# A change to a kernel

A Trainium2 kernel in raw Bass. Each change is traced through the code before it is run; then its result is given, and at the end why.

## The inputs

From the reference program:

~~~python
D_MODEL = 1024
BATCH = 1
SEQ = 256
DEPTH = 4
N_MIXERS = 3
FOX_HEADS = 16
FOX_HEAD_DIM = D_MODEL // FOX_HEADS
Q_BLOCK = 128
S5_GROUP = 16
S5_GROUPS = D_MODEL // S5_GROUP
S5_STATE = 64
SCAN_CHUNK = 128
POOL_WINDOWS = (2, 4, 8, 16)
POOL_GROUP = D_MODEL // len(POOL_WINDOWS)
D_FF = ((8 * D_MODEL + 3 * 256 - 1) // (3 * 256)) * 256
DN_ALPHA = (2.0 * DEPTH) ** 0.25
DN_BETA = (8.0 * DEPTH) ** -0.25
LN_EPS = 1e-5
N_FOX = (DEPTH + 2) // 3
N_S5 = (DEPTH + 1) // 3
N_POOL = DEPTH // 3
kernel_name = "fox_s5_pool_interleaved_deepnorm"
_drawn_inputs = setup_inputs
def setup_inputs(seed: int = 0) -> dict:
    key = jax.random.key(seed)
    ks = jax.random.split(key, 32)
    f32 = jnp.float32
    def nrm(k, shape, sc):
        return jax.random.normal(k, shape, f32) * sc
    d = D_MODEL
    a_im_base = math.pi * jnp.arange(S5_STATE, dtype=f32)
    return {
        "x": nrm(ks[0], (BATCH, SEQ, d), 1.0),
        "ln_g": 1.0 + nrm(ks[1], (DEPTH, 2, d), 0.02),
        "ln_b": nrm(ks[2], (DEPTH, 2, d), 0.02),
        "fox_w_qkv": nrm(ks[3], (N_FOX, d, 3 * d), d ** -0.5),
        "fox_w_f": nrm(ks[4], (N_FOX, d, FOX_HEADS), 0.1 * d ** -0.5),
        "fox_b_f": jax.random.uniform(ks[5], (N_FOX, FOX_HEADS), f32, 1.0, 6.0),
        "fox_w_o": nrm(ks[6], (N_FOX, d, d), DN_BETA * d ** -0.5),
        "s5_w_in": nrm(ks[7], (N_S5, d, d), d ** -0.5),
        "s5_a_re": -0.5 + nrm(ks[8], (N_S5, S5_GROUPS, S5_STATE), 0.01),
        "s5_a_im": a_im_base + nrm(ks[9], (N_S5, S5_GROUPS, S5_STATE), 0.01),
        "s5_log_dt": jax.random.uniform(ks[10], (N_S5, S5_GROUPS), f32, math.log(1e-3), math.log(1e-1)),
        "s5_b_re": nrm(ks[11], (N_S5, S5_GROUPS, S5_STATE, S5_GROUP), (2 * S5_GROUP) ** -0.5),
        "s5_b_im": nrm(ks[12], (N_S5, S5_GROUPS, S5_STATE, S5_GROUP), (2 * S5_GROUP) ** -0.5),
        "s5_c_re": nrm(ks[13], (N_S5, S5_GROUPS, S5_GROUP, S5_STATE), S5_STATE ** -0.5),
        "s5_c_im": nrm(ks[14], (N_S5, S5_GROUPS, S5_GROUP, S5_STATE), S5_STATE ** -0.5),
        "s5_d": nrm(ks[15], (N_S5, d), 1.0),
        "s5_w_glu": nrm(ks[16], (N_S5, d, 2 * d), DN_BETA * d ** -0.5),
        "s5_b_glu": nrm(ks[17], (N_S5, 2 * d), 0.02),
        "pool_w_in": nrm(ks[18], (N_POOL, d, d), d ** -0.5),
        "pool_w_grp": nrm(ks[19], (N_POOL, len(POOL_WINDOWS), POOL_GROUP, POOL_GROUP), POOL_GROUP ** -0.5),
        "pool_scale": 1.0 + nrm(ks[20], (N_POOL, d), 0.02),
        "pool_w_out": nrm(ks[21], (N_POOL, d, d), DN_BETA * d ** -0.5),
        "ffn_w1": nrm(ks[22], (DEPTH, d, D_FF), d ** -0.5),
        "ffn_w3": nrm(ks[23], (DEPTH, d, D_FF), d ** -0.5),
        "ffn_w2": nrm(ks[24], (DEPTH, D_FF, d), DN_BETA * D_FF ** -0.5),
    }
def setup_inputs(seed=0):
    import zlib
    import numpy as np
    out = dict(_drawn_inputs(seed))
    spreads = {}
    factors = {'fox_w_f': 37.087,
     's5_a_re': 64.0,
     's5_a_im': 64.0,
     's5_log_dt': 64.0,
     's5_b_re': 64.0,
     's5_b_im': 64.0,
     's5_c_re': 64.0,
     's5_c_im': 64.0,
     's5_b_glu': 28.294,
     'pool_scale': 76.324}
    for name, (base, spread) in spreads.items():
        noise = np.random.default_rng([zlib.crc32(name.encode()), seed]).standard_normal(out[name].shape)
        drawn = base * np.exp(spread * noise) if base else spread * noise
        out[name] = __import__('jax').numpy.asarray(drawn.astype(out[name].dtype))
    for name, factor in factors.items():
        out[name] = (out[name] * factor).astype(out[name].dtype)
    return out
~~~

## The kernel

This version passes the check below. Parts that the changes do not touch are left out, as marked.

~~~python
from contextlib import ExitStack
import numpy as np
import concourse.bass as bass
from concourse import mybir
F32 = mybir.dt.float32
F32R = mybir.dt.float32r
I32 = mybir.dt.int32
ALU = mybir.AluOpType
ACT = mybir.ActivationFunctionType
AX_X = mybir.AxisListType.X
P = 128
SEQ = 256
D = 1024
KC = D // P
TM = SEQ // P
HALF = 512
DEPTH = 4
D_FF = 2816
FCH = D_FF // P
HEADS, HD = 16, 64
PAIRS = HEADS // 2
GROUPS, GC, ST = 64, 16, 64
STEP = P // GC
NBLK = SEQ // STEP
WINDOWS = (2, 4, 8, 16)
ALPHA = (2.0 * DEPTH) ** 0.25
LN_EPS = 1e-5
NEG = -1.0e30
RAW = 6
SPL = 3
T_FOX = KC + 2 * PAIRS + KC
T_S5 = KC + 2 * KC
T_POOL = KC + 2 + KC
T_FFN = 3 * FCH
MIXERS = ("fox", "s5", "pool", "fox")
MIX_TILES = {"fox": T_FOX, "s5": T_S5, "pool": T_POOL}
C_ID = 0
C_PERM = C_ID + P
C_MASK = C_PERM + P
C_HOT = C_MASK + 2 * P
C_SGN = C_HOT + HEADS
C_NSGN = C_SGN + 1
C_EPS = C_NSGN + 1
C_ID16 = C_EPS + 1
C_INV = C_ID16 + GC
C_N = C_INV + 4 * 16
EXP_C = [1 / 5040, 1 / 720, 1 / 120, 1 / 24, 1 / 6, 0.5]
LN2_HI, LN2_LO = 0.693145751953125, 1.42860677e-06
TWO_PI = (6.28125, 0.0019350051879882812, 3.019916e-07)
MAGIC = 12582912.0
# ... lines 51 to 65 left out
def build(nc, t, layers=DEPTH, last_ffn=True):
# ... lines 67 to 73 left out
    with ExitStack() as ctx:
        def sb(name, shape, dt=F32):
            return ctx.enter_context(nc.sbuf_tensor(name, shape, dt))
        def sem(name):
            return ctx.enter_context(nc.semaphore(name))
        bank = [ctx.enter_context(nc.psum_tensor(f"bank{i}", [P, HALF], F32)) for i in range(8)]
# ... lines 80 to 96 left out
        slot = [sb(f"slot{i}", [P, 2 * D]) for i in range(5)]
# ... lines 98 to 103 left out
        pscale = sb("pscale", [P, KC])
        mag8 = sb("mag8", [P, GROUPS])
        turn = sb("turn", [P, GROUPS])
        def overlay(*specs):
            with ExitStack() as inner:
                return [inner.enter_context(nc.sbuf_tensor(n, s, d)) for n, s, d in specs]
        KQ = HD + HEADS
        ohi, olo = overlay(("ohi", [P, KC, SEQ], F32R), ("olo", [P, KC, SEQ], F32R))
        cosT, sinT = overlay(("cosT", [P, GROUPS, NBLK], F32), ("sinT", [P, GROUPS, NBLK], F32))
        sb("held", [P, 2 * KC * SEQ])
        qa, ka, vt, sc, pT, zg, ones = overlay(
            ("qa", [KQ, HEADS, SEQ], F32), ("ka", [KQ, HEADS, SEQ], F32), ("vt", [P, TM, D], F32),
            ("sc", [P, 2, 3 * P], F32), ("pT", [P, 2, 3 * P], F32), ("zg", [HEADS, 4, SEQ], F32), ("ones", [HEADS, SEQ], F32))
        BT = sb("BT", [P, GROUPS, P])
        CT = sb("CT", [P, GROUPS, STEP, GC])
        ones_row = CT[0:1, 0, :, :].rearrange("p d c -> p (d c)")
        bglu = BT[0:1, 0:16, :].rearrange("p g n -> p (g n)")
        res = slot[0][:, :].rearrange("p (m d) -> p m d", m=TM)
# ... lines 122 to 135 left out
        h_ready, hhi_ready, hlo_ready = sem("h_ready"), sem("hhi_ready"), sem("hlo_ready")
        dve_own, act_own, pool_own = sem("dve_own"), sem("act_own"), sem("pool_own")
        stored = sem("stored")
        gate_ps, gate_z, gate_l, ka_rows, qa_rows = sem("gate_ps"), sem("gate_z"), sem("gate_l"), sem("ka_rows"), sem("qa_rows")
        v_sb, q_sb, k_sb = sem("v_sb"), sem("q_sb"), sem("k_sb")
        s_ps, s_sb, e_sb, p_sb = sem("s_ps"), sem("s_sb"), sem("e_sb"), sem("p_sb")
        pT_ps, pT_sb, o_ps, ohi_sb, olo_sb = sem("pT_ps"), sem("pT_sb"), sem("o_ps"), sem("ohi_sb"), sem("olo_sb")
        prm_act, prm_dve = sem("prm_act"), sem("prm_dve")
        lam_ready = sem("lam_ready")
        wb_ps, bt_sb, bt_sb2, m_ps, m_sb, m_sb2, m_d, m_st, zero_st, tables = (
            sem(n) for n in ("wb_ps", "bt_sb", "bt_sb2", "m_ps", "m_sb", "m_sb2", "m_d", "m_st", "zero_st", "tables"))
        ug_sb = sem("ug_sb")
        tp_ld = [sem(f"tp_ld{j}") for j in range(4)]
        u_sb, u2_ld, uT_ps, uT_sb = sem("u_sb"), sem("u2_ld"), sem("uT_ps"), sem("uT_sb")
        st_ps, st_sb, sw_ps, rot_sb, g_sb, gw_ps, hs_sb = (sem(n) for n in ("st_ps", "st_sb", "sw_ps", "rot_sb", "g_sb", "gw_ps", "hs_sb"))
        y_ps, y_sb, yt_ld, yT_ps, yhi_sb, ylo_sb = (sem(n) for n in ("y_ps", "y_sb", "yt_ld", "yT_ps", "yhi_sb", "ylo_sb"))
        glu_ps, sig_sb = sem("glu_ps"), sem("sig_sb")
        pads_zero = sem("pads_zero")
        pu_sb, pm_sb, phi_sb, plo_sb = sem("pu_sb"), sem("pm_sb"), sem("phi_sb"), sem("plo_sb")
        pg_ps, zhi_sb, zlo_sb = sem("pg_ps"), sem("zhi_sb"), sem("zlo_sb")
        ident = cst[:, C_ID:C_ID + P]
        sgn = cst[:, C_SGN:C_SGN + 1]
        nsgn = cst[:, C_NSGN:C_NSGN + 1]
        def g3(s, a=0, n=GROUPS, w=NBLK):
            return slot[s][:, a:a + n * w].rearrange("p (g n) -> p g n", g=n)
        u_tm = slot[0][:, :].rearrange("p (m d) -> p m d", m=TM)
        U2 = slot[4][:, :].rearrange("p (s c) -> p s c", s=STEP)
        Msb = slot[2][:, :].rearrange("p (g n) -> p g n", g=16)
        U2s = slot[4][:, :].rearrange("p (s g c) -> p g s c", s=STEP, g=16)
        Ug = slot[0][:, :].rearrange("p (g s c) -> p g s c", g=16, s=STEP)
        Ust, Ssb, rot = g3(2), g3(3), g3(4)
        BA, BB = (slot[1][:, i * D:(i + 1) * D].rearrange("p (g c) -> p g c", g=GROUPS) for i in range(2))
        CA, CB = (slot[3][:, i * D:(i + 1) * D].rearrange("p (g c) -> p g c", g=GROUPS) for i in range(2))
        y_tm = slot[4][:, :].rearrange("p (m d) -> p m d", m=TM)
        PADT = 16
        ub = [slot[1][:, i * 272:(i + 1) * 272] for i in range(6)]
        FIRST = [(cst[:, :], t["consts"]), (ln_col[:, :, :, :], t["ln_col"]), (wf[:, :, :, :], t["wf"]), (bf[:, :], t["bf"]),
                 (prm[:, :, :], t["s5_prm"])]
        LATER = [(dcol[:, :], t["s5_dcol"]), (slot[1][:, :], t["s5_B"]), (slot[3][:, :], t["s5_C"]),
                 (pscale[:, :], t["pool_scale"])]
        ctx.enter_context(nc.allow_low_precision(reason="float32r halves of float32 values"))
        block = ctx.enter_context(nc.Block())
        @block.sync
        def _(sp):
            sp.dma_start(x_tm[:, :, :], t["x"].rearrange("(m p) d -> p m d", m=TM)).then_inc(x_landed, 16)
            for dst, src in FIRST:
                sp.dma_start(dst, src).then_inc(small_landed, 16)
            for c in range(RAW):
                sp.dma_start(raw[:, c, :], t["w"][c]).then_inc(raw_landed[c], 16)
            for dst, src in LATER:
                sp.dma_start(dst, src).then_inc(later_landed, 16)
            rounds = n_tiles // RAW
            with sp.Fori(1, rounds) as i:
                for c in range(RAW):
                    sp.wait_ge(w_lo, RAW * i + (c + 1 - RAW))
                    sp.dma_start(raw[:, c, :], t["w"][RAW * i + c]).then_inc(raw_landed[c], 16)
            for c in range(n_tiles - rounds * RAW):
                sp.wait_ge(w_lo, RAW * (rounds - 1) + c + 1)
                sp.dma_start(raw[:, c, :], t["w"][RAW * rounds + c]).then_inc(raw_landed[c], 16)
        @block.gpsimd
        def _(pool):
# ... lines 197 to 204 left out
            def step(ins):
                own[0] += 1
                ins.then_inc(pool_own, 1)
                pool.wait_ge(pool_own, own[0])
            TT = nc.gpsimd.tensor_tensor
            TS = nc.gpsimd.tensor_scalar
            def cmul(yr, yi, ar, ai, br, bi, t1, t2):
                step(TT(t1, ar, br, ALU.mult))
                step(TT(t2, ai, bi, ALU.mult))
                step(TT(yr, t1, t2, ALU.subtract))
                step(TT(t1, ar, bi, ALU.mult))
                step(TT(t2, ai, br, ALU.mult))
                step(TT(yi, t1, t2, ALU.add))
            def s5_parameters():
                G = GROUPS
                def r(i, n=1):
                    return slot[0][:, i * G:(i + n) * G]
# ... lines 222 to 230 left out
                for k in (1, 2, 4):
                    bc = lambda v: v[:, k - 1:k, :].to_broadcast([P, k, G])
                    cmul(pr[:, k:2 * k, :], pi[:, k:2 * k, :], pr[:, 0:k, :], pi[:, 0:k, :], bc(pr), bc(pi), ta[:, 0:k, :], tb[:, 0:k, :])
                zr, zi = r(0), r(1)
                step(TS(r(5), pr[:, 0, :], -1.0, None, ALU.add))
                step(TT(r(3), r(5), ar, ALU.mult))
                step(TT(r(4), pi[:, 0, :], ai, ALU.mult))
                step(TT(r(3), r(3), r(4), ALU.add))
                step(TT(zr, r(3), den, ALU.mult))
                step(TT(r(3), pi[:, 0, :], ar, ALU.mult))
# ... lines 241 to 243 left out
                step(TS(zi, r(3), sgn, None, ALU.mult))
                wide = lambda v: v.unsqueeze(2).to_broadcast([P, G, GC])
                wA = slot[4][:, 0:D].rearrange("p (g c) -> p g c", g=G)
                wB = slot[4][:, D:2 * D].rearrange("p (g c) -> p g c", g=G)
# ... lines 248 to 251 left out
                step(TT(BA, BA, wide(zr), ALU.mult))
                step(TT(BA, BA, wA, ALU.add))
                step(TT(BB, BB, wide(zr), ALU.mult))
                step(TT(BB, BB, wB, ALU.subtract))
# ... lines 256 to 262 left out
                step(TT(r(4), r(3), r(3), ALU.mult))
                step(TT(mag8[:, :], r(4), r(4), ALU.mult))
                nc.gpsimd.memset(slot[4][:, 0:1], 0.0).then_inc(lam_ready, 1)
            def s5_tables():
# ... lines 267 to 273 left out
                for i in range(GROUPS // nb):
                    gs = slice(i * nb, (i + 1) * nb)
                    pw = lambda v, k: v[:, gs, :].unsqueeze(3).to_broadcast([P, nb, k, GC])
                    cw = lambda v, k: v[:, gs, :].unsqueeze(2).to_broadcast([P, nb, k, GC])
                    step(TT(CT[:, gs, :, :], pw(prg, STEP), cw(CA, STEP), ALU.mult))
                    step(TT(tC, pw(pig, STEP), cw(CB, STEP), ALU.mult))
                    step(TT(CT[:, gs, :, :], CT[:, gs, :, :], tC, ALU.add))
                    step(TT(BTs[:, gs, 0:7, :], pw(prb, 7), cw(BA, 7), ALU.mult))
                    step(TT(tW, pw(pib, 7), cw(BB, 7), ALU.mult))
                    step(TT(BTs[:, gs, 0:7, :], BTs[:, gs, 0:7, :], tW, ALU.add))
                    nc.gpsimd.tensor_copy(BTs[:, gs, 7, :], BA[:, gs, :])
                def r(i):
                    return slot[4][:, D // 2 + i * GROUPS:D // 2 + (i + 1) * GROUPS]
# ... lines 287 to 302 left out
            for l in range(layers):
# ... lines 304 to 313 left out
                for k in range(2):
# ... lines 315 to 325 left out
                    for m in range(TM):
                        pool.wait_ge(xn_ready[m], n + 1)
                        step(TT(x_tm[:, m, :], res[:, m, :], gb[:, 0, :], ALU.mult))
                        TT(x_tm[:, m, :], x_tm[:, m, :], gb[:, 1, :], ALU.add).then_inc(x_ready, 1)
                    n += 1
        @block.scalar
        def _(act):
            nxt = [0]
            own = [0]
            def step(ins):
                own[0] += 1
                ins.then_inc(act_own, 1)
                act.wait_ge(act_own, own[0])
            def hi(c, k=0):
                act.wait_ge(raw_landed[c % RAW], 16 * (c // RAW + 1) + 16 * k)
                if c >= SPL:
                    act.wait_ge(w_used, c - SPL + 1 + RAW * k)
                nc.scalar.activation(whi[:, c % SPL, :], raw[:, c % RAW, :], ACT.Copy).then_inc(w_hi, 1)
            def hi_to(c):
                while nxt[0] <= min(c, n_tiles - 1):
                    hi(nxt[0])
                    nxt[0] += 1
            def ln(n, ahead):
# ... lines 349 to 359 left out
                for b in range(4):
                    if b % 2:
                        act.wait_ge(xnT_ready, 4 * (n + 1) + b + 1)
                        for q in range(2):
                            cols = slice(q * SEQ, (q + 1) * SEQ)
                            k = 2 * b + q
                            if n < 0:
                                ins = nc.scalar.copy(xval[:, b, cols], bank[4 + b][:, cols])
                            else:
                                ins = nc.scalar.activation(xval[:, b, cols], bank[4 + b][:, cols], ACT.Identity,
# ... lines 370 to 376 left out
                def chunk(c, k=0, dc=0):
                    t0 = T0 + 3 * c
                    hi(t0 + 2, k)
                    act.wait_ge(w_used, t0 + (0 if c else 1) + RAW * k)
                    nc.scalar.activation(silu[:, :], bank[4][:, 0:SEQ], ACT.Silu).then_inc(silu_ready, 1)
                    hi(t0 + 3, k)
                    act.wait_ge(h_ready, E0 + c + 1 + 2 * k)
                    nc.scalar.activation(hhi[:, c % 2, :], hval[:, :], ACT.Copy).then_inc(hhi_ready, 1)
                    hi(t0 + 4, k)
# ... lines 386 to 398 left out
            def fox(l, f):
# ... lines 400 to 409 left out
                for j in range(2):
                    act.wait_ge(w_used, T0 + KC)
                    nc.scalar.copy(vt[:, 0, j * HALF:(j + 1) * HALF], bank[j][:, :]).then_inc(v_sb, 1)
                E1 = PAIRS * f
                E2 = HEADS * f
                for j in range(PAIRS + 2):
# ... lines 416 to 418 left out
                    if j < PAIRS:
                        act.wait_ge(w_used, tq + 1)
                        for s in range(2):
                            nc.scalar.copy(qa[0:HD, 2 * j + s, :], bank[4][s * HD:(s + 1) * HD, 0:SEQ]).then_inc(q_sb, 1)
                        hi_to(tq + 3)
                    if j >= 2:
                        for s in range(2):
                            act.wait_ge(pT_ps, E2 + 2 * (j - 2) + s + 1)
                            if j >= 3:
                                act.wait_ge(o_ps, E1 + j - 2)
                            nc.scalar.copy(pT[:, s, :], bank[s][:, 0:3 * P]).then_inc(pT_sb, 1)
                    if 1 <= j <= PAIRS:
                        for s in range(2):
# ... lines 432 to 436 left out
                    if j >= 2:
                        act.wait_ge(o_ps, E1 + j - 1)
                        nc.scalar.copy(ohi[:, j - 2, :], bank[2 + j % 2][:, 0:SEQ]).then_inc(ohi_sb, 1)
                for c in range(KC - 1):
                    hi_to(T0 + KC + 2 * PAIRS + c + 2)
            def s5(l):
                T0 = starts[l]
                for c in range(KC):
                    hi_to(T0 + c + 2)
                    act.wait_ge(wb_ps, 2 * c + 1)
                    nc.scalar.copy(BT[:, 8 * c:8 * c + 4, :], bank[4 + (2 * c) % 4][:, :].rearrange("p (g n) -> p g n", g=4)).then_inc(bt_sb, 1)
                act.wait_ge(x_ready, TM * 2 * l)
                act.wait_ge(w_used, T0 + KC)
                for j in range(2):
                    nc.scalar.copy(u_tm[:, 0, j * HALF:(j + 1) * HALF], bank[j][:, :]).then_inc(u_sb, 1)
                act.wait_ge(u_sb, 4)
                for j in range(4):
                    for m in range(TM):
                        act.dma_start(U2[32 * j + 16 * m:32 * j + 16 * m + 16, :, :], u_tm[:, m, 256 * j:256 * j + 256]).then_inc(u2_ld, 16)
                for b in range(2):
                    act.wait_ge(m_ps, 2 * b + 1)
                    nc.scalar.copy(Msb[:, 8 * b:8 * b + 4, :], bank[4 + 2 * b][:, :].rearrange("p (g n) -> p g n", g=4)).then_inc(m_sb, 1)
                    if b == 0:
                        act.wait_ge(u2_ld, 16 * 8)
                        nc.scalar.copy(Ug[:, 0:8, :, :], U2s[:, 0:8, :, :]).then_inc(ug_sb, 1)
                act.wait_ge(m_d, 1)
                act.wait_ge(zero_st, 16 * 8)
                toep = t["toep"].rearrange("p (g n) -> p g n", g=GROUPS)
                for s in range(STEP):
                    for j in range(4):
                        act.dma_start(toep[s * GC:(s + 1) * GC, 16 * j:16 * j + 16, s * GC:P],
                                      Msb[32 * j:32 * j + GC, :, 0:P - s * GC]).then_inc(m_st, 16)
                act.wait_ge(m_st, 16 * 32)
                for j in range(4):
                    act.wait_ge(uT_ps, j + 1)
                    nc.scalar.copy(Ust[:, 16 * j:16 * j + 16, :], bank[4 + j][:, :].rearrange("p (g n) -> p g n", g=16)).then_inc(uT_sb, 1)
                for j in range(4):
                    act.wait_ge(st_ps, j + 1)
                    act.dma_start(BT[:, 16 * j:16 * j + 16, :], t["toep"][:, j * 2 * D:(j + 1) * 2 * D].rearrange("p (g n) -> p g n", g=16)).then_inc(tp_ld[j], 16)
                    nc.scalar.copy(Ssb[:, 16 * j:16 * j + 16, :], bank[j][:, :].rearrange("p (g n) -> p g n", g=16)).then_inc(st_sb, 1)
                ys = slot[3][:, :].rearrange("p (s g c) -> p g s c", s=STEP, g=16)
                for b in range(4):
                    act.wait_ge(y_ps, b + 1)
                    nc.scalar.activation(ys[:, 4 * b:4 * b + 4, :, :], bank[b][:, :].rearrange("p (g s c) -> p g s c", g=4, s=STEP), ACT.Gelu_apprx_tanh).then_inc(y_sb, 1)
                act.dma_start(bglu, t["b_glu"]).then_inc(bglu_landed, 16)
                act.wait_ge(y_sb, 4)
                for j in range(4):
                    for m in range(TM):
                        act.dma_start(y_tm[:, m, 256 * j:256 * j + 256], slot[3][32 * j + 16 * m:32 * j + 16 * m + 16, :]).then_inc(yt_ld, 16)
                for b in range(4):
                    act.wait_ge(yT_ps, b + 1)
                    nc.scalar.copy(ohi[:, 2 * b:2 * b + 2, :], bank[4 + b][:, :].rearrange("p (k t) -> p k t", k=2)).then_inc(yhi_sb, 1)
                for j in range(2):
                    for c in range(KC):
                        hi_to(min(T0 + KC + j * KC + c + 2, T0 + T_S5))
                    for m in range(TM):
                        if m == 0:
                            act.wait_ge(glu_ps, j + 1)
                        else:
                            act.wait_ge(w_used, T0 + KC + (j + 1) * KC)
                        nc.scalar.activation(slot[1][:, (2 * j + m) * HALF:(2 * j + m + 1) * HALF], bank[4 - 4 * j + 2 * m + 1][:, :], ACT.Sigmoid).then_inc(sig_sb, 1)
            def poolmix(l):
                T0 = starts[l]
                act.wait_ge(later_landed, 16 * len(LATER))
                act.wait_ge(pads_zero, 1)
                for c in range(KC):
                    hi_to(T0 + c + 2)
                    act.wait_ge(w_used, T0 + c + 1)
                    if c >= 2:
                        act.wait_ge(pm_sb, c - 1)
                    nc.scalar.copy(ub[c % 2][:, PADT:], bank[c % 2][:, 0:SEQ]).then_inc(pu_sb, 1)
                    if c >= 1:
                        act.wait_ge(pm_sb, c)
                        nc.scalar.copy(ohi[:, c - 1, :], slot[3][:, ((c - 1) % 2) * SEQ:((c - 1) % 2 + 1) * SEQ]).then_inc(phi_sb, 1)
                act.wait_ge(pm_sb, KC)
                nc.scalar.copy(ohi[:, KC - 1, :], slot[3][:, ((KC - 1) % 2) * SEQ:((KC - 1) % 2 + 1) * SEQ]).then_inc(phi_sb, 1)
                for c in range(2):
                    hi_to(T0 + KC + c + 2)
# ... lines 515 to 546 left out
        def _(dve):
            nxt = [0]
            own = [0]
            V = nc.vector
            def step(ins):
                own[0] += 1
                ins.then_inc(dve_own, 1)
                dve.wait_ge(dve_own, own[0])
            def lo(c, k=0):
                dve.wait_ge(w_hi, c + 1 + RAW * k)
                V.tensor_tensor(wlo[:, c % SPL, :], raw[:, c % RAW, :], whi[:, c % SPL, :].bitcast(F32), ALU.subtract).then_inc(w_lo, 1)
            def lo_to(c):
                while nxt[0] <= min(c, n_tiles - 1):
                    lo(nxt[0])
                    nxt[0] += 1
            def residual(n, m, j, src):
                if n > 0 and j == 0:
                    dve.wait_ge(x_ready, TM * (n - 1) + m + 1)
                cols = slice(j * HALF, (j + 1) * HALF)
                step(V.scalar_tensor_tensor(res[:, m, cols], x_tm[:, m, cols], ALPHA, src, ALU.mult, ALU.add))
                return V.bn_stats(stats[:, m, j, :], res[:, m, cols])
            def mean_rstd(n, m):
                dve.wait_ge(std_ready, TM * n + m + 1)
                step(V.reciprocal(rstd[:, m, :], std[:, m, :]))
            def ln(n, ahead, last_tile=None, glu=None):
                if n >= 0:
# ... lines 573 to 590 left out
                    if n == n_ln - 1:
                        dve.wait_ge(gb_landed, 32 * n_ln)
                        for m in range(TM):
                            dve.wait_ge(var_ready, TM * n + m + 1)
                            step(V.scalar_tensor_tensor(x_tm[:, m, :], res[:, m, :], mv[:, m, 0:1], gb[:, 0, :], ALU.subtract, ALU.mult))
                            mean_rstd(n, m)
                            V.scalar_tensor_tensor(x_tm[:, m, :], x_tm[:, m, :], rstd[:, m, :], gb[:, 1, :], ALU.mult, ALU.add).then_inc(x_ready, 1)
                        return
                    mean_rstd(n, 1)
# ... lines 600 to 603 left out
                def x_lo(b):
                    dve.wait_ge(xval_ready[b % 2], 2 * (n + 1) + b // 2 + 1)
                    dve.wait_ge(xhi_ready, 4 * (n + 1) + b + 1)
                    V.tensor_tensor(xlo[:, 2 * b:2 * b + 2, :], xval[:, b, :].rearrange("p (k t) -> p k t", k=2),
                                    xhi[:, 2 * b:2 * b + 2, :].bitcast(F32), ALU.subtract).then_inc(xT_ready, 1)
# ... lines 609 to 625 left out
                def gate(c, k=0):
                    dve.wait_ge(silu_ready, E0 + c + 1 + 2 * k)
                    dve.wait_ge(w_used, T0 + 3 * c + (1 if c else 2) + RAW * k)
                    V.tensor_tensor(hval[:, :], bank[5][:, 0:SEQ], silu[:, :], ALU.mult).then_inc(h_ready, 1)
                def gate_lo(c, k=0):
                    dve.wait_ge(hhi_ready, E0 + c + 1 + 2 * k)
                    V.tensor_tensor(hlo[:, c % 2, :], hval[:, :], hhi[:, c % 2, :].bitcast(F32), ALU.subtract).then_inc(hlo_ready, 1)
                def chunk(c, k=0):
                    t0 = T0 + 3 * c
                    lo(t0 + 2, k)
                    gate(c, k)
                    lo(t0 + 3, k)
                    gate_lo(c, k)
                    lo(t0 + 4, k)
                    dve.wait_ge(hlo_ready, E0 + c + 1 + 2 * k)
# ... lines 641 to 649 left out
            def fox(l, f):
# ... lines 651 to 653 left out
                dve.wait_ge(gate_ps, f + 1)
                step(V.tensor_scalar(zg[:, 0, :], bank[3][0:HEADS, 0:SEQ], bf[:, f:f + 1], None, ALU.add))
                step(V.tensor_scalar(zg[:, 3, :], zg[:, 0, :], -1.0, None, ALU.mult))
                V.tensor_tensor(zg[:, 1, :], zg[:, 0, :], zg[:, 3, :], ALU.max).then_inc(gate_z, 1)
                step(V.tensor_scalar(zg[:, 3, :], zg[:, 3, :], 0.0, 8.0, ALU.max, ALU.mult))
                step(V.memset(ones[:, :], 1.0))
                dve.wait_ge(gate_l, f + 1)
                step(V.scalar_tensor_tensor(zg[:, 1, :], zg[:, 2, :], 8.0, zg[:, 3, :], ALU.mult, ALU.add))
                step(V.tensor_tensor_scan(zg[:, 0, :], ones[:, :], zg[:, 1, :], 0.0, ALU.mult, ALU.add))
                V.tensor_copy(ka[HD:KQ, :, :], zg[:, 0, :].unsqueeze(1).to_broadcast([HEADS, HEADS, SEQ])).then_inc(ka_rows, 1)
                for c in range(KC):
                    lo_to(T0 + c + 2)
# ... lines 666 to 670 left out
                for j in range(PAIRS + 2):
# ... lines 672 to 685 left out
                    if 1 <= j <= PAIRS:
                        for s in range(2):
# ... lines 688 to 690 left out
                            V.tensor_tensor_reduce(sc[:, s, 0:P], bank[6 + s][:, 0:P], cst[:, C_MASK + P:C_MASK + 2 * P], 1.0, NEG,
                                                   ALU.add, ALU.max, smx[:, s, 0:1])
                            step(V.tensor_tensor_reduce(sc[:, s, P:3 * P], bank[6 + s][:, P:3 * P], cst[:, C_MASK:C_MASK + 2 * P], 1.0, NEG,
                                                        ALU.add, ALU.max, smx[:, s, 1:2]))
                            V.tensor_scalar(smx[:, s, 2:4], smx[:, s, 0:2], -0.125, None, ALU.mult).then_inc(s_sb, 1)
                    if j >= 2:
# ... lines 697 to 700 left out
            def vexp(y, x, a, b, ci):
                step(V.tensor_scalar(a, x, 1.4426950408889634, MAGIC, ALU.mult, ALU.add))
                step(V.tensor_scalar(a, a, MAGIC, None, ALU.subtract))
                step(V.tensor_scalar(a, a, -127.0, 128.0, ALU.max, ALU.min))
                step(V.scalar_tensor_tensor(b, a, -LN2_HI, x, ALU.mult, ALU.add))
                step(V.scalar_tensor_tensor(b, a, -LN2_LO, b, ALU.mult, ALU.add))
                step(V.tensor_scalar(ci.bitcast(I32), a, 127.0, float(1 << 23), ALU.add, ALU.mult))
                step(V.tensor_scalar(y, b, EXP_C[0], None, ALU.mult))
                for cf in EXP_C[1:] + [1.0]:
                    step(V.scalar_tensor_tensor(y, y, cf, b, ALU.add, ALU.mult))
                step(V.tensor_scalar(y, y, 1.0, None, ALU.add))
                step(V.tensor_tensor(y, y, ci, ALU.mult))
            def cmul(yr, yi, ar, ai, br, bi, t1, t2):
                step(V.tensor_tensor(t1, ar, br, ALU.mult))
                step(V.tensor_tensor(t2, ai, bi, ALU.mult))
                step(V.tensor_tensor(yr, t1, t2, ALU.subtract))
                step(V.tensor_tensor(t1, ar, bi, ALU.mult))
                step(V.tensor_tensor(t2, ai, br, ALU.mult))
                step(V.tensor_tensor(yi, t1, t2, ALU.add))
            def s5_angles(part):
                def r(i, n=1):
                    return slot[0][:, i * GROUPS:(i + n) * GROUPS]
# ... lines 723 to 731 left out
                if part == 3:
                    step(V.tensor_scalar(t1, th, 1.0 / (2 * np.pi), MAGIC, ALU.mult, ALU.add))
                    step(V.tensor_scalar(t1, t1, MAGIC, None, ALU.subtract))
                    for cpart in TWO_PI:
                        step(V.scalar_tensor_tensor(th, t1, -cpart, th, ALU.mult, ALU.add))
                    step(V.tensor_scalar(r(4), th, np.pi, -np.pi, ALU.min, ALU.max))
                if part == 4:
                    step(V.tensor_scalar(t1, r(4), np.pi / 2, -2 * np.pi, ALU.is_gt, ALU.mult))
                    step(V.scalar_tensor_tensor(t2, r(4), np.pi / 2, t1, ALU.add, ALU.add))
                    step(V.tensor_scalar(r(5), t2, np.pi, -np.pi, ALU.min, ALU.max))
                if part == 5:
                    step(V.tensor_tensor(t1, ar, ar, ALU.mult))
                    step(V.tensor_tensor(t2, ai, ai, ALU.mult))
                    step(V.tensor_tensor(t1, t1, t2, ALU.add))
                    V.reciprocal(den, t1).then_inc(prm_dve, 1)
            def s5(l, n):
                T0 = starts[l]
                G = GROUPS
                for c in range(KC):
                    lo_to(T0 + c + 2)
                    dve.wait_ge(wb_ps, 2 * c + 2)
                    V.tensor_copy(BT[:, 8 * c + 4:8 * c + 8, :], bank[5 + (2 * c) % 4][:, :].rearrange("p (g n) -> p g n", g=4)).then_inc(bt_sb2, 1)
                dve.wait_ge(x_ready, TM * 2 * l)
                dve.wait_ge(w_used, T0 + KC)
                for j in range(2):
                    V.tensor_copy(u_tm[:, 1, j * HALF:(j + 1) * HALF], bank[2 + j][:, :]).then_inc(u_sb, 1)
                tD = hval[:, :].rearrange("p (g c) -> p g c", g=16)
                step(V.tensor_tensor(tD, dcol[:, :].unsqueeze(2).to_broadcast([P, 16, GC]),
                                     cst[:, C_ID16:C_ID16 + GC].unsqueeze(1).to_broadcast([P, 16, GC]), ALU.mult))
                dve.wait_ge(m_ps, 2)
                V.tensor_copy(Msb[:, 4:8, :], bank[5][:, :].rearrange("p (g n) -> p g n", g=4))
                dve.wait_ge(u2_ld, 16 * 8)
                V.tensor_copy(Ug[:, 8:16, :, :], U2s[:, 8:16, :, :]).then_inc(ug_sb, 1)
                dve.wait_ge(m_ps, 4)
                step(V.tensor_copy(Msb[:, 12:16, :], bank[7][:, :].rearrange("p (g n) -> p g n", g=4)))
                dve.wait_ge(m_sb, 2)
                V.tensor_tensor(Msb[:, :, 0:GC], Msb[:, :, 0:GC], tD, ALU.add).then_inc(m_d, 1)
                dec = g3(1)
                step(V.tensor_copy(dec, mag8[:, :].unsqueeze(2).to_broadcast([P, G, NBLK])))
                step(V.memset(dec[:, :, 0:1], 0.0))
                tmp0 = g3(0)
                for j in range(4):
                    q = slice(16 * j, 16 * j + 16)
                    dve.wait_ge(st_sb, j + 1)
                    step(V.tensor_tensor(rot[:, q, :], Ssb[:, q, :], cosT[:, q, :], ALU.mult))
                    dve.wait_ge(sw_ps, j + 1)
                    step(V.tensor_tensor(tmp0[:, q, :], bank[4 + j][:, :].rearrange("p (g n) -> p g n", g=16), sinT[:, q, :], ALU.mult))
                    step(V.tensor_tensor(rot[:, q, :], rot[:, q, :], tmp0[:, q, :], ALU.subtract))
                for j in range(4):
                    c = slice(HALF * j, HALF * (j + 1))
                    V.tensor_tensor_scan(slot[3][:, c], slot[1][:, c], slot[4][:, c], 0.0, ALU.mult, ALU.add).then_inc(g_sb, 1)
                Hs = g3(1)
                dve.wait_ge(g_sb, 4)
                step(V.memset(Hs[:, :, 0:1], 0.0))
                for j in range(4):
                    q = slice(16 * j, 16 * j + 16)
                    step(V.tensor_tensor(rot[:, q, :], Ssb[:, q, :], cosT[:, q, :], ALU.mult))
                    dve.wait_ge(gw_ps, j + 1)
                    step(V.tensor_tensor(tmp0[:, q, :], bank[4 + j][:, :].rearrange("p (g n) -> p g n", g=16), sinT[:, q, :], ALU.mult))
                    V.tensor_tensor(Hs[:, q, 1:NBLK], rot[:, q, 0:NBLK - 1], tmp0[:, q, 0:NBLK - 1], ALU.add).then_inc(hs_sb, 1)
                dve.wait_ge(y_ps, 4)
                V.memset(ones_row, 1.0).then_inc(ones_set, 1)
                for b in range(4):
                    dve.wait_ge(yhi_sb, b + 1)
                    V.tensor_tensor(olo[:, 2 * b:2 * b + 2, :], bank[4 + b][:, :].rearrange("p (k t) -> p k t", k=2),
                                    ohi[:, 2 * b:2 * b + 2, :].bitcast(F32), ALU.subtract).then_inc(ylo_sb, 1)
                def glu(m, j):
                    dve.wait_ge(sig_sb, 2 * j + m + 1)
                    q = slice((2 * j + m) * HALF, (2 * j + m + 1) * HALF)
                    step(V.tensor_tensor(slot[3][:, q], bank[4 - 4 * j + 2 * m][:, :], slot[1][:, q], ALU.mult))
                    return slot[3][:, q]
                for j in range(2):
                    for c in range(KC):
                        lo_to(min(T0 + KC + j * KC + c + 2, T0 + T_S5))
                    for m in range(TM):
                        if j == 0:
                            residual(n, m, 0, glu(m, 0))
                return glu
            def poolmix(l):
                T0 = starts[l]
                V.memset(slot[1][:, 0:6 * 272], 0.0).then_inc(pads_zero, 1)
                dve.wait_ge(pads_zero, 1)
                for c in range(KC):
# ... lines 815 to 820 left out
                    for i in range(w + 1):
                        sh = 1 << i
                        off += sh
                        d = ub[2 + i]
                        step(V.tensor_tensor(d[:, off:], s[:, off:], s[:, off - sh:272 - sh], ALU.add))
                        s = d
                    if c >= 2:
# ... lines 828 to 867 left out
        def _(pe):
            mm = nc.tensor.matmul
            def x_split(n, kc):
                if n is not None and kc % 2 == 0:
                    pe.wait_ge(xT_ready, 4 * n + kc // 2 + 1)
            def fm(c, k, dst, bhi, blo, chunks=None, w_at=None, n=None):
                chunks = list(range(KC)) if chunks is None else chunks
                w_at = (lambda i: slice(i * P, (i + 1) * P)) if w_at is None else w_at
                s = c % SPL
                for i, kc in enumerate(chunks):
                    x_split(n, kc)
                    wh, wl = whi[:, s, w_at(i)], wlo[:, s, w_at(i)]
                    mm(dst, wh, bhi[:, kc, :], start=(i == 0), stop=False)
                    mm(dst, wh, blo[:, kc, :], start=False, stop=False)
                    ins = mm(dst, wl, bhi[:, kc, :], start=False, stop=(i == len(chunks) - 1))
                return ins
            def tm(c, a_hi, a_lo, banks, first, last, done=None):
                s = c % SPL
                for m in range(TM):
                    cols = slice(m * P, (m + 1) * P)
                    for j in range(2):
                        mm(banks[2 * m + j][:, :], a_hi[:, cols], whi[:, s, j * HALF:(j + 1) * HALF], start=first, stop=False)
                    for j in range(2):
                        mm(banks[2 * m + j][:, :], a_hi[:, cols], wlo[:, s, j * HALF:(j + 1) * HALF], start=False, stop=False)
                    for j in range(2):
                        ins = mm(banks[2 * m + j][:, :], a_lo[:, cols], whi[:, s, j * HALF:(j + 1) * HALF], start=False, stop=last)
                    if done is not None:
                        done(m, ins)
                return ins
            def tm_end(acts, ready):
                ready(0)
                for i, b in ((0, 0), (0, 1), (1, 0), (1, 1), (0, 2), (1, 2), (0, 3), (1, 3)):
# ... lines 900 to 903 left out
                    cols, half = slice(m * P, (m + 1) * P), slice(b % 2 * HALF, (b % 2 + 1) * HALF)
                    mm(bank[b][:, :], a_hi[:, cols], whi[:, s, half], start=False, stop=False)
                    mm(bank[b][:, :], a_hi[:, cols], wlo[:, s, half], start=False, stop=False)
                    ins = mm(bank[b][:, :], a_lo[:, cols], whi[:, s, half], start=False, stop=(i == 1))
# ... lines 908 to 911 left out
            def used(ins):
                ins.then_inc(w_used, 1)
            def lnT(n, src):
                for m in range(TM):
                    if n >= 0:
                        pe.wait_ge(xn_ready[m], n + 1)
                    for b in range(4):
                        for q in range(2):
                            ins = nc.tensor.transpose(bank[4 + b][:, q * SEQ + m * P:q * SEQ + (m + 1) * P],
                                                      src[:, m, (2 * b + q) * P:(2 * b + q + 1) * P], ident)
                        if m == TM - 1:
                            ins.then_inc(xnT_ready, 1)
# ... lines 924 to 927 left out
                def up(c, k=0, first=False):
                    t0 = T0 + (3 * c - 1 if not first else 0)
                    pe.wait_ge(w_lo, t0 + 1 + RAW * k)
                    if E0 + c >= 1:
                        pe.wait_ge(silu_ready, E0 + c + 2 * k)
                    ins = fm(t0, k, bank[4][:, 0:SEQ], xhi, xlo, n=n if first else None)
                    used(ins)
                    pe.wait_ge(w_lo, t0 + 2 + RAW * k)
                    if E0 + c >= 1:
                        pe.wait_ge(h_ready, E0 + c + 2 * k)
                    ins = fm(t0 + 1, k, bank[5][:, 0:SEQ], xhi, xlo)
                    used(ins)
                def down(c, k=0, first=False):
                    t = T0 + 3 * c + 4
                    pe.wait_ge(w_lo, t + 1 + RAW * k)
                    pe.wait_ge(hlo_ready, E0 + c + 1 + 2 * k)
                    ins = tm(t, hhi[:, c % 2, :], hlo[:, c % 2, :], acc, first, False)
                    used(ins)
# ... lines 946 to 957 left out
                def ready(i):
                    pe.wait_ge(w_lo, t + i + 1)
                    pe.wait_ge(hlo_ready, E0 + h + i + 1)
                tm_end([(t + i, hhi[:, (h + i) % 2, :], hlo[:, (h + i) % 2, :]) for i in range(2)], ready)
            def fox(l, f, n):
# ... lines 963 to 973 left out
                    def logits_read(m, ins):
                        if m == 0:
                            pe.wait_ge(gate_z, f + 1)
                    used(tm(T0 + c, xhi[:, c, :], xlo[:, c, :], bank[0:4], c == 0, c == KC - 1, logits_read if c == 0 else None))
                for j in range(PAIRS + 2):
# ... lines 979 to 1000 left out
                    if 1 <= j <= PAIRS:
# ... lines 1002 to 1006 left out
                        for s in range(2):
                            h = 2 * (j - 1) + s
                            if j >= 2:
                                pe.wait_ge(s_sb, E2 + 2 * (j - 2) + s + 1)
                            mm(bank[6 + s][:, 0:P], qa[:, h, 0:P], ka[:, h, 0:P], start=True, stop=True)
                            mm(bank[6 + s][:, P:3 * P], qa[:, h, P:SEQ], ka[:, h, :], start=True, stop=True).then_inc(s_ps, 1)
                    if j >= 2:
                        o = bank[2 + j % 2]
                        if j >= 4:
                            pe.wait_ge(olo_sb, E1 + j - 3)
                        for s in range(2):
                            h = 2 * (j - 2) + s
                            pe.wait_ge(pT_sb, E2 + h + 1)
                            dst = slice(s * HD, (s + 1) * HD)
                            mm(o[dst, 0:SEQ], vt[:, 0, h * HD:(h + 1) * HD], pT[:, s, 0:SEQ], start=True, stop=False)
                            ins = mm(o[dst, P:SEQ], vt[:, 1, h * HD:(h + 1) * HD], pT[:, s, SEQ:3 * P], start=False, stop=True)
                        ins.then_inc(o_ps, 1)
                T1 = T0 + KC + 2 * PAIRS
# ... lines 1025 to 1030 left out
            def s5(l, n):
# ... lines 1032 to 1047 left out
                for b in range(4):
                    for q in range(4):
                        for j in range(4):
                            g = 16 * j + 4 * b + q
                            lhs = slot[1][:, g * GC:g * GC + 32]
                            mm(bank[4 + b][32 * j:32 * j + 32, q * P:q * P + GC], lhs, CA[:, g, :], start=True, stop=True)
                            ins = mm(bank[4 + b][32 * j:32 * j + 32, q * P + GC:(q + 1) * P], lhs,
                                     CT[:, g, 0:STEP - 1, :].rearrange("p d c -> p (d c)"), start=True, stop=True)
                    ins.then_inc(m_ps, 1)
                pe.wait_ge(ug_sb, 2)
                pe.wait_ge(m_d, 1)
                for j in range(4):
                    for g in range(16):
                        ins = nc.tensor.transpose(bank[4 + j][:, g * NBLK:(g + 1) * NBLK], slot[0][32 * j:32 * j + 32, g * P:(g + 1) * P],
                                                  cst[32 * j:32 * j + 32, C_ID + 32 * j:C_ID + 32 * j + 32])
                    ins.then_inc(uT_ps, 1)
                for j in range(4):
                    pe.wait_ge(uT_sb, j + 1)
                    for g in range(16):
                        ins = mm(bank[j][:, g * NBLK:(g + 1) * NBLK], BT[:, 16 * j + g, :], Ust[:, 16 * j + g, :], start=True, stop=True)
                    ins.then_inc(st_ps, 1)
                perm = cst[:, C_PERM:C_PERM + P]
                for j in range(4):
                    pe.wait_ge(st_sb, j + 1)
                    mm(bank[4 + j][:, :], perm, slot[3][:, j * HALF:(j + 1) * HALF], start=True, stop=True).then_inc(sw_ps, 1)
                pe.wait_ge(st_sb, 4)
                def y_at(g):
                    j, b, q = g // 16, g % 16 // 4, g % 4
                    return bank[b][32 * j:32 * j + 32, q * P:(q + 1) * P], (0, 32 * j)
                for g in range(GROUPS):
                    if g % 16 == 0:
                        pe.wait_ge(tp_ld[g // 16], 16)
                    dst, pos = y_at(g)
                    mm(dst, Ust[:, g, :], BT[:, g, :], start=(g % 4 == 0), stop=False, tile_position=pos, skip_group_check=True)
                for j in range(4):
                    pe.wait_ge(g_sb, 4)
                    mm(bank[4 + j][:, :], perm, slot[3][:, j * HALF:(j + 1) * HALF], start=True, stop=True).then_inc(gw_ps, 1)
                pe.wait_ge(hs_sb, 4)
                for b in range(4):
                    for q in range(4):
                        for j in range(4):
                            g = 16 * j + 4 * b + q
                            dst, pos = y_at(g)
                            ins = mm(dst, slot[1][:, g * NBLK:(g + 1) * NBLK], CT[:, g, :, :].rearrange("p d c -> p (d c)"),
                                     start=False, stop=True, tile_position=pos, skip_group_check=True)
                    ins.then_inc(y_ps, 1)
                def bias(j, b):
                    v = b % 2
                    mm(bank[4 - 4 * j + b][:, :], ones_row, bglu[:, v * D + j * HALF:v * D + (j + 1) * HALF], start=True, stop=False)
                pe.wait_ge(ones_set, 1)
                pe.wait_ge(bglu_landed, 16)
                for b in range(4):
                    pe.wait_ge(y_sb, b + 1)
                    bias(1, b)
                pe.wait_ge(yt_ld, 16 * 8)
                for b in range(4):
                    for q in range(2):
                        for m in range(TM):
                            ins = nc.tensor.transpose(bank[4 + b][:, q * SEQ + m * P:q * SEQ + (m + 1) * P], y_tm[:, m, (2 * b + q) * P:(2 * b + q + 1) * P], ident)
                    ins.then_inc(yT_ps, 1)
                T1 = T0 + KC
                for b in range(4):
                    pe.wait_ge(ylo_sb, b + 1)
                    bias(0, b)
                for j in range(2):
                    banks = bank[4 - 4 * j:8 - 4 * j]
                    for c in range(KC):
                        pe.wait_ge(w_lo, T1 + j * KC + c + 1)
                        def done(m, ins):
                            if m == 0:
                                ins.then_inc(glu_ps, 1)
                        ins = tm(T1 + j * KC + c, ohi[:, c, :], olo[:, c, :], banks, False, c == KC - 1, done if c == KC - 1 else None)
                        used(ins)
            def poolmix(l, n):
# ... lines 1122 to 1172 left out
    def fm(a, c):
        tiles.append(a[:, c * P:(c + 1) * P].reshape(KC, P, P).transpose(1, 0, 2).reshape(P, D))
    def tm(a, kc):
        tiles.append(a[kc * P:(kc + 1) * P, :])
# ... lines 1177 to 1212 left out
def kernel(**inputs):
# ... lines 1214 to 1216 left out
    def col(a):
        return np.ascontiguousarray(np.moveaxis(a.reshape(*a.shape[:-1], KC, P), -1, 0))
    def state_rows(top, bottom):
        return np.concatenate([top.swapaxes(0, 1), bottom.swapaxes(0, 1)], 0)
    are, aim, ldt = w["s5_a_re"][0], w["s5_a_im"][0], w["s5_log_dt"][0]
# ... lines 1222 to 1243 left out
    for name, a in arrays.items():
        a = np.ascontiguousarray(a)
        in_map[f"in_{name}"] = a
        t[name] = nc.dram_tensor(f"in_{name}", a.shape, mybir.dt.from_np(a.dtype), kind="ExternalInput").ap()
    t["toep"] = nc.dram_tensor("toep", (P, GROUPS * P), F32, kind="Internal").ap()
    t["out"] = nc.dram_tensor("out", (SEQ, D), F32, kind="ExternalOutput").ap()
# ... lines 1250 to 1253 left out
~~~

## The check

Each version is built for the chip and then run in the instruction-level simulator with its race detector on. The run must end, and the outputs must be finite and agree with the reference within bounds. A version can fail by a data race, a semaphore race, a deadlock, NaN or inf, wrong values, a read of memory that it has not written, or a refusal by the build. The simulator fills memory that was never written with NaN and refuses most reads of bytes that still belong to an earlier tile.

## Change 1, to the kernel above

~~~diff
--- before.py
+++ after.py
@@ -163,7 +163,7 @@
         Msb = slot[2][:, :].rearrange("p (g n) -> p g n", g=16)
         U2s = slot[4][:, :].rearrange("p (s g c) -> p g s c", s=STEP, g=16)
         Ug = slot[0][:, :].rearrange("p (g s c) -> p g s c", g=16, s=STEP)
-        Ust, Ssb, rot = g3(2), g3(3), g3(4)
+        Ust, Ssb, rot = g3(1), g3(3), g3(4)
         BA, BB = (slot[1][:, i * D:(i + 1) * D].rearrange("p (g c) -> p g c", g=GROUPS) for i in range(2))
         CA, CB = (slot[3][:, i * D:(i + 1) * D].rearrange("p (g c) -> p g c", g=GROUPS) for i in range(2))
         y_tm = slot[4][:, :].rearrange("p (m d) -> p m d", m=TM)
@@ -466,14 +466,15 @@
                     for j in range(4):
                         act.dma_start(toep[s * GC:(s + 1) * GC, 16 * j:16 * j + 16, s * GC:P],
                                       Msb[32 * j:32 * j + GC, :, 0:P - s * GC]).then_inc(m_st, 16)
-                act.wait_ge(m_st, 16 * 32)
                 for j in range(4):
                     act.wait_ge(uT_ps, j + 1)
                     nc.scalar.copy(Ust[:, 16 * j:16 * j + 16, :], bank[4 + j][:, :].rearrange("p (g n) -> p g n", g=16)).then_inc(uT_sb, 1)
                 for j in range(4):
                     act.wait_ge(st_ps, j + 1)
+                    nc.scalar.copy(Ssb[:, 16 * j:16 * j + 16, :], bank[j][:, :].rearrange("p (g n) -> p g n", g=16)).then_inc(st_sb, 1)
+                act.wait_ge(m_st, 16 * 32)
+                for j in range(4):
                     act.dma_start(BT[:, 16 * j:16 * j + 16, :], t["toep"][:, j * 2 * D:(j + 1) * 2 * D].rearrange("p (g n) -> p g n", g=16)).then_inc(tp_ld[j], 16)
-                    nc.scalar.copy(Ssb[:, 16 * j:16 * j + 16, :], bank[j][:, :].rearrange("p (g n) -> p g n", g=16)).then_inc(st_sb, 1)
                 ys = slot[3][:, :].rearrange("p (s g c) -> p g s c", s=STEP, g=16)
                 for b in range(4):
                     act.wait_ge(y_ps, b + 1)
@@ -766,9 +767,6 @@
                 step(V.tensor_copy(Msb[:, 12:16, :], bank[7][:, :].rearrange("p (g n) -> p g n", g=4)))
                 dve.wait_ge(m_sb, 2)
                 V.tensor_tensor(Msb[:, :, 0:GC], Msb[:, :, 0:GC], tD, ALU.add).then_inc(m_d, 1)
-                dec = g3(1)
-                step(V.tensor_copy(dec, mag8[:, :].unsqueeze(2).to_broadcast([P, G, NBLK])))
-                step(V.memset(dec[:, :, 0:1], 0.0))
                 tmp0 = g3(0)
                 for j in range(4):
                     q = slice(16 * j, 16 * j + 16)
@@ -777,10 +775,15 @@
                     dve.wait_ge(sw_ps, j + 1)
                     step(V.tensor_tensor(tmp0[:, q, :], bank[4 + j][:, :].rearrange("p (g n) -> p g n", g=16), sinT[:, q, :], ALU.mult))
                     step(V.tensor_tensor(rot[:, q, :], rot[:, q, :], tmp0[:, q, :], ALU.subtract))
+                    if j == 1:
+                        dec = g3(2)
+                        dve.wait_ge(m_st, 16 * 32)
+                        step(V.tensor_copy(dec, mag8[:, :].unsqueeze(2).to_broadcast([P, G, NBLK])))
+                        step(V.memset(dec[:, :, 0:1], 0.0))
                 for j in range(4):
                     c = slice(HALF * j, HALF * (j + 1))
-                    V.tensor_tensor_scan(slot[3][:, c], slot[1][:, c], slot[4][:, c], 0.0, ALU.mult, ALU.add).then_inc(g_sb, 1)
-                Hs = g3(1)
+                    V.tensor_tensor_scan(slot[3][:, c], slot[2][:, c], slot[4][:, c], 0.0, ALU.mult, ALU.add).then_inc(g_sb, 1)
+                Hs = g3(2)
                 dve.wait_ge(g_sb, 4)
                 step(V.memset(Hs[:, :, 0:1], 0.0))
                 for j in range(4):
@@ -1088,7 +1091,7 @@
                         for j in range(4):
                             g = 16 * j + 4 * b + q
                             dst, pos = y_at(g)
-                            ins = mm(dst, slot[1][:, g * NBLK:(g + 1) * NBLK], CT[:, g, :, :].rearrange("p d c -> p (d c)"),
+                            ins = mm(dst, slot[2][:, g * NBLK:(g + 1) * NBLK], CT[:, g, :, :].rearrange("p d c -> p (d c)"),
                                      start=False, stop=True, tile_position=pos, skip_group_check=True)
                     ins.then_inc(y_ps, 1)
                 def bias(j, b):
~~~

### Trace

1. Hunks in order.
 - `Ust` moves from `g3(2)` to `g3(1)`. `Ssb` and `rot` stay in slots 3 and 4.
 - scalar `s5`: `act.wait_ge(m_st, 16 * 32)` moves below the four `Ust` copies and the four `Ssb` copies. The four `BT` loads (`tp_ld[j]`) move into a loop of their own after it.
 - vector `s5`: the `dec` copy and memset leave slot 1 and the place before the first rotation loop.
 - vector `s5`: they come back inside that loop at `j == 1`, in slot 2, behind `dve.wait_ge(m_st, 16 * 32)`. The scan reads `slot[2]`, and `Hs = g3(2)`.
 - tensor `s5`: the state matmul reads `slot[2]` as its first operand. No new buffer and no shape change.

2. Slot 1 before the new `Ust` write. Contents are `BA` and `BB`, columns 0:1024 and 1024:2048. Does a reader remain when the scalar engine writes columns 0:512 for `j = 0`?
 - One visible reader is the Toeplitz product, `lhs = slot[1][:, g * GC:g * GC + 32]`, for g = 0 up to g = 63 (columns 1008:1040).
 - Those matmuls precede the transposes that increment `uT_ps`, and the scalar copy waits `uT_ps >= j + 1`. The Trainium skill's TensorE page states that matmuls complete in program order, so `uT_ps = 1` covers all 256 (b, q, j, product) pairs feeding `m_ps`.
 - Another reader is gpsimd in `s5_tables` (`cw(BA, 7)`, `cw(BB, 7)` and the copy into `BTs[:, gs, 7, :]`). The tensor waits on `tables` are in left-out lines. The old vector write of `dec` into slot 1 stood behind `m_ps >= 4` and `m_sb >= 2`. The new writer stands behind `uT_ps >= 1`, which follows `m_ps = 4` on the tensor queue, and behind its own `m_sb` copies and `m_d`. Any gpsimd ordering that reached the tensor engine before the last `m_ps` therefore reaches the new writer as well. Nothing printed shows a weaker link.

3. Slot 1 after the write. Does anything overwrite `Ust` before its second reading by `mm(dst, Ust[:, g, :], BT[:, g, :], ...)`?
 - `dec` and `Hs` no longer touch slot 1. The next printed writer is the sigmoid into `slot[1][:, ...]`, behind `glu_ps >= 1`, many tensor instructions after `y_ps`. `Ust` survives.
 - First read: `pe.wait_ge(uT_sb, j + 1)` then `Ust[:, 16 * j + g, :]`. For j = 0 it reads columns 0:512, for j = 3 columns 1536:2048, exactly what copy j wrote. The alias is shared by writer and both readers.

4. Slot 2 as `Msb`, then `dec`. Can the `dec` copy land while a store to `toep` still reads `Msb`?
 - Stores: s = 0..7 by j = 0..3, so 32 DMAs with 16 each, total 512. The vector waits `m_st >= 512`, the total, so no partial count of one DMA can stand for another. The Trainium skill's DMA page says only the full count means all data landed; here the full sum is needed, so that hazard of shared semaphores does not arise.
 - Other accesses to `Msb`: scalar copies (`m_sb` reached 2 before the `tD` add), vector copies of 4:8 and 12:16, and the add that increments `m_d`. The scalar engine issued the stores only after `act.wait_ge(m_d, 1)`. So `m_st = 512` also orders the vector's own last write of `Msb`, without a direct wait.
 - Does the tensor engine read slot 2 in this span? `Ust` used to be there, and is now in slot 1. None printed.

5. `dec` values. At j = 1 the copy covers all 64 groups by 32 blocks, 2048 columns, once. The memset of `dec[:, :, 0:1]` follows after `step`, and is itself stepped. The first scan comes after the loop ends at j = 3, reading `slot[2][:, 0:512]`. Both writes have completed. `mag8` is read later than before, so its producer gains time. The decay at each group's column 0 is 0, so the scan restarts per group as before.

6. Deadlock question: the vector now stops at j = 1 for `m_st`. The 32 stores are issued by the scalar engine before its `uT_ps` wait, after `m_d` and `zero_st`. None depends on rotation, `sw_ps` or `g_sb`. The scalar engine itself waits for `uT_ps`, `st_ps` and then `m_st`; `st_ps` needs `uT_sb` and `BT` only. The tensor engine's `sw_ps` matmuls need `st_sb`, which now comes before the `m_st` wait. No cycle.

7. The `BT` loads. Before, load j followed `st_ps >= j + 1`; now all four follow `st_ps >= 4` and `m_st >= 512`.
 - Overwrite hazard: the state matmuls read `BT[:, 16 * j + g, :]`; `st_ps = 4` ends all of them.
 - Source hazard: each load reads a full row stretch of `toep`, written by the stores and by the zero stores. The wait for `m_st` still precedes the loads on the same issuing engine, and `zero_st >= 128` was waited earlier.
 - Consumers: `pe.wait_ge(tp_ld[g // 16], 16)` at g = 0, 16, 32, 48. Each semaphore receives one DMA of 16. Placed after the four `sw_ps` matmuls, so the delayed loads block nothing they depend on.
 - Later writer: `bglu` loads into `BT[0:1, ...]` after `y_ps >= 4`, past every Toeplitz read.

8. The `Ssb` copies no longer wait for `m_st`. Slot 3 held `CA` and `CB`, whose printed tensor reader is the `m_ps` product, before `uT_ps`; gpsimd's reads have the same chain as step 2. `st_ps >= 1` is behind all that. The vector's `rot` write to slot 4 could now start earlier than the stores finish: slot 4 was `U2`, read by the two `Ug` copies, and both increment `ug_sb`, awaited at 2 by the tensor engine before the transposes. `tmp0` in slot 0 overwrites `Ug` only after `sw_ps`, after those transposes. So the removed wait protected neither.

9. Scan and `Hs`. The scans write slot 3 from slots 2 and 4; `dve.wait_ge(g_sb, 4)` then guards the memset of `Hs[:, :, 0:1]`, so the `dec` reads are finished. At q = 0:16 the add writes columns 1:32 of each group, and at j = 3 the last quarter. The memset supplies column 0. `pe.wait_ge(hs_sb, 4)` precedes `slot[2][:, g * NBLK:(g + 1) * NBLK]`, for g = 0 at 0:32 and g = 63 at 2016:2048. All 2048 columns are written under that view.

10. PSUM: bank 4 + j is read by the `Ust` copy, and the `sw_ps` matmul into it waits `st_sb >= j + 1`, a later scalar instruction. Bank j is read by the `Ssb` copy, and Toeplitz outputs into banks 0..3 wait `st_sb >= 4`. The gw matmuls wait `g_sb >= 4`, after every vector read of banks 4..7. Accumulation flags are unaltered.

11. Slot 2 after s5. Left-out lines may use it. The old layout had tensor reads of `Ust` there until the Toeplitz products; the new one extends them to `y_ps = 4`. Printed later vector and scalar work waits `y_ps`, and apart from the `dec` and `Hs` accesses no printed line touches slot 2 in that span. The gpsimd lines of the layer loop are partly left out, so a small doubt stays.

12. The two tiles have in effect exchanged slots, with the one new lifetime overlap (`Msb` against `dec`) fenced. The riskiest new access is the `dec` copy into slot 2, closed by `dve.wait_ge(m_st, 16 * 32)`; next is the `Ust` write over `BA`, closed by `act.wait_ge(uT_ps, j + 1)`. The forecast is a pass.

Verdict before the run: it passes the check (chance of passing: 92 in 100).

### Result

The version passed the check.

## Why change 1 passed

A near version failed with a data race:

~~~text
RaceCondition: Single-core race (core 0)
READ(toep) without proper synchronization with prior op WRITE(toep) that updates m_st to 16, but this READ only waited on m_st >= 0. Both are SDMA packets (numbered per (queue, engine) ring, over the whole run, in the order their producers registered them): prior is packets on HWDGE queue of Activation (qActDynamicHW) engines 0,1,2,3,4,5,6,7,8,9,10,11,12,13,14,15 (#8 on engine 0); current is packets on HWDGE queue of Activation (qActDynamicHW) engines 0,1,2,3,4,5,6,7,8,9,10,11,12,13,14,15 (#40 on engine 0): the two DMAs spray these bytes over their engines differently (or the simulator does no [cut]
[cut]
~~~

From that version to this one:

~~~diff
--- before.py
+++ after.py
@@ -472,6 +472,8 @@
                 for j in range(4):
                     act.wait_ge(st_ps, j + 1)
+                    nc.scalar.copy(Ssb[:, 16 * j:16 * j + 16, :], bank[j][:, :].rearrange("p (g n) -> p g n", g=16)).then_inc(st_sb, 1)
+                act.wait_ge(m_st, 16 * 32)
+                for j in range(4):
                     act.dma_start(BT[:, 16 * j:16 * j + 16, :], t["toep"][:, j * 2 * D:(j + 1) * 2 * D].rearrange("p (g n) -> p g n", g=16)).then_inc(tp_ld[j], 16)
-                    nc.scalar.copy(Ssb[:, 16 * j:16 * j + 16, :], bank[j][:, :].rearrange("p (g n) -> p g n", g=16)).then_inc(st_sb, 1)
                 ys = slot[3][:, :].rearrange("p (s g c) -> p g s c", s=STEP, g=16)
                 for b in range(4):
~~~

The easiest place to break was the trip through DRAM. Thirty-two stores write the `Msb` blocks into `toep` and increment `m_st`; four loads read it back into `BT`. The change removes the early `act.wait_ge(m_st, 16 * 32)` so that the `Ust` and `Ssb` copies can run first, then restores the wait directly before the load loop. 8 * 4 stores of 16 give 512, the full total, so no partial count can pass.

The near version has no such wait before its loads. Its message reports a READ of `toep` that "only waited on m_st >= 0" against a WRITE that "updates m_st to 16": likely load `j = 0` against the first store, since both touch the first sixteen groups. Both run on the Activation queue, and the message does not accept that as an order. The deciding rule is in the Trainium skill's DMA page: two DMAs on one queue are not ordered, and the issuer must wait for the completion semaphore. The vector engine's own `dve.wait_ge(m_st, 16 * 32)` comes at `j == 1` and gates none of those loads.

That vector wait closes the other new risk, `dec` over `Msb` in slot 2 while stores still read it. `Ust` over `BA` in slot 1 is held back by `act.wait_ge(uT_ps, j + 1)`.

On a chip. No chip run of this version is shown, and a pass in the simulator leaves that open.

The trace in hindsight. The forecast was right. Step 7 decided it: the `m_st` wait still precedes the loads on the engine that issues them, and the near version's race confirms the need for it. Step 4 closed the slot 2 reuse.

Step 2 is false in "all 256 (b, q, j, product) pairs": 4 * 4 * 4 * 2 is 128 matmuls. The ordering argument is unaffected.

Step 2's gpsimd chain and the doubt in step 11 rested on left-out lines. The pass settles both for the simulator only.

To carry over. When a semaphore wait is moved later so that other work can run first, check that it still stands, with the full count of every store, before the DMA that reads the stored bytes, on the engine that issues that DMA.
